# A change to a kernel

A Trainium2 kernel in Tile for eight cores. Each change is traced through the code before it is run; then its result is given, and at the end why.

## The inputs

From the reference program:

~~~python
D_MODEL = 1024
BATCH = 1
SEQ = 512
DEPTH = 2
CHUNK = 64
HEAD_DIM = 64
ROPE_THETA = 10000.0
EPS = 1e-6
NEG = -1e30
SWA_WINDOW = 128
SWA_CHUNKS = SWA_WINDOW // CHUNK
SWA_Q_HEADS = 8
SWA_KV_HEADS = 2
SWA_GROUP = SWA_Q_HEADS // SWA_KV_HEADS
SWA_WIDTH = SWA_Q_HEADS * HEAD_DIM
SWA_KV_WIDTH = SWA_KV_HEADS * HEAD_DIM
SSM_WIDTH = 256
SSM_GROUP_CH = 16
SSM_GROUPS = SSM_WIDTH // SSM_GROUP_CH
SSM_STATE = 64
SSM_DT_MIN = 1e-3
SSM_DT_MAX = 1e-1
FOX_HEADS = 4
FOX_WIDTH = FOX_HEADS * HEAD_DIM
FOX_BLOCK = 128
MIX_WIDTH = SWA_WIDTH + SSM_WIDTH + FOX_WIDTH
D_FF = 2816
IN_SIZES = (SWA_WIDTH, SWA_KV_WIDTH, SWA_KV_WIDTH, SSM_WIDTH, FOX_WIDTH, FOX_WIDTH, FOX_WIDTH, FOX_HEADS)
IN_WIDTH = sum(IN_SIZES)
IN_SPLITS = tuple(int(s) for s in np.cumsum(IN_SIZES)[:-1])
MIX_SPLITS = (SWA_WIDTH, SWA_WIDTH + SSM_WIDTH)
kernel_name = "hymba_swa_s5_fox_macaron_trunk"
~~~

The reference program's inputs, by name, type and shape, before any split over the cores:

~~~text
x: bfloat16 [1, 512, 1024]
norm_gains: bfloat16 [2, 6, 1024]
ffn1_gate: bfloat16 [2, 1024, 2816]
ffn1_up: bfloat16 [2, 1024, 2816]
ffn1_down: bfloat16 [2, 2816, 1024]
w_in: bfloat16 [2, 1024, 1796]
swa_sinks: bfloat16 [2, 8]
ssm_lambda_re: bfloat16 [2, 16, 64]
ssm_lambda_im: bfloat16 [2, 16, 64]
ssm_log_dt: bfloat16 [2, 16]
ssm_b_re: bfloat16 [2, 16, 64, 16]
ssm_b_im: bfloat16 [2, 16, 64, 16]
ssm_c_re: bfloat16 [2, 16, 16, 64]
ssm_c_im: bfloat16 [2, 16, 16, 64]
ssm_d: bfloat16 [2, 256]
ssm_glu_w: bfloat16 [2, 256, 256]
ssm_glu_b: bfloat16 [2, 256]
fox_f_bias: bfloat16 [2, 4]
mix_norm_gain: bfloat16 [2, 1024]
w_out: bfloat16 [2, 1024, 1024]
ffn2_gate: bfloat16 [2, 1024, 2816]
ffn2_up: bfloat16 [2, 1024, 2816]
ffn2_down: bfloat16 [2, 2816, 1024]
~~~

## The kernel

This version passes the check below. Parts that the changes do not touch are left out, as marked.

~~~python
import contextlib
import heapq
import math
import ml_dtypes
import numpy as np
from concourse import mybir
import concourse.bass as bass
BF = mybir.dt.bfloat16
F32 = mybir.dt.float32
AF = mybir.ActivationFunctionType
ALU = mybir.AluOpType
AX = mybir.AxisListType
W8 = ("core_a", "core_b", "hbm")
G8 = [list(range(8))]
EPS = 1e-6
NEG = -1e30
MAGIC = 12582912.0
DEPTH = 2
FT = (128, 128, 96)
class Tasks:
    HOP = 0.16
    def __init__(self, banks):
        self.free = {}
        self.now = 0.0
        self.heap = []
        self.n = 0
        self.wants = {}
        self.banks = banks
        self.bank_queue = []
    def spawn(self, gen, t=None):
        ev = Event()
        self._push(self.now if t is None else t, gen, ev)
        return ev
    def _push(self, t, gen, ev, late=0):
        self.n += 1
        heapq.heappush(self.heap, (t, late, self.n, gen, ev))
    def run(self):
        while self.heap:
            t, _, _, gen, ev = heapq.heappop(self.heap)
            self.now = t
            if gen in self.wants:
                f = self.free.get(self.wants[gen], 0.0)
                if f > t + 1e-6:
                    self._push(f, gen, ev, 1)
                    continue
                del self.wants[gen]
            try:
                y = next(gen)
            except StopIteration:
                ev.fire(self, t)
                continue
            if isinstance(y, Event):
                if y.time is None:
                    y.waiters.append((t, gen, ev))
                else:
                    self._push(max(t, y.time), gen, ev)
            elif y == "bank":
                if self.banks:
                    self.banks -= 1
                    self._push(t, gen, ev)
                else:
                    self.bank_queue.append((t, gen, ev))
            elif y == "free":
                if self.bank_queue:
                    t2, g2, e2 = self.bank_queue.pop(0)
                    self._push(max(t, t2), g2, e2)
                else:
                    self.banks += 1
                self._push(t, gen, ev)
            elif isinstance(y, str):
                self.wants[gen] = y
                self._push(t, gen, ev, 1)
            elif isinstance(y, Lock):
                if y.held:
                    y.queue.append((t, gen, ev))
                else:
                    y.held = True
                    self._push(t, gen, ev)
            else:
                for eng, dur in y:
                    if eng is not None:
                        t = max(t, self.free.get(eng, 0.0))
                        self.free[eng] = t + dur
                        t += self.HOP
                    t += dur
                self._push(t, gen, ev)
        assert not self.bank_queue
class Lock:
    def __init__(self):
        self.held = False
        self.queue = []
    def release(self, tasks):
        self.held = bool(self.queue)
        if self.queue:
            t, gen, ev = self.queue.pop(0)
            tasks._push(max(t, tasks.now), gen, ev)
class Event:
    def __init__(self):
        self.time = None
        self.waiters = []
    def fire(self, tasks, t):
        self.time = t
        for t2, gen, ev in self.waiters:
            tasks._push(max(t, t2), gen, ev)
def input_shard_spec():
    spec = {
# ... lines 107 to 150 left out
def kernel(tc, ins, outs):
# ... lines 152 to 158 left out
    with contextlib.ExitStack() as es:
# ... lines 160 to 162 left out
        ps = es.enter_context(tc.psum_pool(name="ps", bufs=1))
        tasks = Tasks(8)
        heavy = Lock()
        def bank(shape, dt=F32, name="bank"):
            return ps.tile(list(shape), dt, tag="bank", bufs=8, name=name)
        def wk(shape, dt, name, s, bufs=1):
            return work.tile(list(shape), dt, tag=f"{name}_{s}", name=name, bufs=bufs)
        def fl(t):
            return t[:].rearrange("p a b -> p (a b)")
        def r8(ap):
            return ap.rearrange("p (r f) -> p r f", r=8)
# ... lines 174 to 176 left out
        ident_t = const.tile([128, 128], BF, name="ident")
        pair_t = const.tile([128, 128], F32, name="pair")
        grow = const.tile([128, 128], BF, name="grow")
        h = [const.tile([128, 2, 128], F32, name=f"h{s}") for s in range(2)]
        hx = [work.tile([32, 1024], BF, tag=t_, name="hx") for t_ in ("Pf_x", "gst")]
        def load_x(s):
            nc.sync.dma_start(out=hx[s][:], in_=x[0, bass.ds(pid * 32 + s * 256, 32), :])
        grow2 = const.tile([24, 128], BF, name="grow2")
# ... lines 185 to 188 left out
        raw = const.tile([128, 5, 2], BF, name="ssm_raw")
# ... lines 190 to 196 left out
        ones_b = const.tile([128, 128], BF, name="ones_b")
        nc.vector.memset(ones_b[:], 1.0)
        negrow = const.tile([1, 64], BF, name="negrow")
        nc.vector.memset(negrow[:], NEG)
        mhalf = const.tile([128, 4], F32, name="mhalf")
        nc.vector.memset(mhalf[:], -0.5)
        epsv = const.tile([128, 3], F32, name="epsv")
        nc.vector.memset(epsv[:, 0:2], EPS)
        nc.vector.memset(epsv[:, 2:3], 16 * EPS)
        warm = const.tile([33, 4], F32, name="warm")[32:33, :]
        nc.scalar.activation(warm[:], mhalf[32:33, :], AF.Exp)
        ss = [const.tile([128, 4], F32, name=f"ss{s}") for s in range(2)]
        gT = const.tile([128, 96], F32, name="gT")
        gT2 = const.tile([128, 24], F32, name="gT2")
        hglub = const.tile([128, 4], F32, name="hglub")
        gmix = const.tile([128, 2, 8], F32, name="gmix")
        def prep_gains():
            yield "bank"
            gt_ps = bank([128, 96], BF, name="gt_ps")
            nc.tensor.transpose(gt_ps[:], grow[0:96, :], ident[0:96, 0:96])
            nc.vector.tensor_copy(gT[:], gt_ps[:])
            yield "free"
            yield [("pe", 0.1), ("dve", 0.2)]
        def load_gains2():
            nc.sync.dma_start(out=grow2[0:16, 0:64], in_=mg[:, 0:512].rearrange("l (r p) -> l r p", p=64))
            nc.sync.dma_start(out=grow2[0:8, 64:128], in_=mg[:, 768:1024].rearrange("l (r p) -> l r p", p=64))
            nc.sync.dma_start(out=grow2[16:20, :], in_=mg[:, 512:768].rearrange("l (k p) -> l k p", p=128))
            nc.sync.dma_start(out=grow2[20:24, :], in_=ins["ssm_glu_b"].rearrange("l (k p) -> l k p", p=128))
        def prep_gains2():
            yield "bank"
            gt_ps = bank([128, 24], BF, name="gt_ps")
            nc.tensor.transpose(gt_ps[:], grow2[:], ident[0:24, 0:24])
            nc.vector.tensor_copy(gT2[:], gt_ps[:])
            yield "free"
            nc.vector.tensor_scalar(hglub[:], gT2[:, 20:24], 0.5, None, ALU.mult)
            for l in range(2):
                nc.vector.tensor_copy(gmix[0:64, l, :], gT2[0:64, 8 * l:8 + 8 * l])
                nc.vector.tensor_copy(
                    gmix[64:128, l, :].rearrange("p (d t) -> p d t", t=2),
                    gT2[64:128, 4 * l:4 + 4 * l].unsqueeze(2).to_broadcast([64, 4, 2]),
                )
            yield [("pe", 0.1), ("dve", 0.2)]
        def gpre(l, i):
            return gT[:, (l * 6 + i) * 8:(l * 6 + i) * 8 + 8]
        last_loads = []
        load_after = []
        def load(free=False, **kw):
            d = nc.sync.dma_start(**kw)
            if not free:
                tc.add_manual_dep(
                    d.ins, load_after.pop() if load_after else last_loads[-2].ins.name,
                    mybir.DependencyInfo(mybir.DependencyClass.Sync, mybir.DependencyReason.DATA),
                    reason="few weight loads in flight",
                )
            last_loads.append(d)
        def load_gpost(l, i):
            gp = wp.tile([128, 2, 128], BF, name=f"gpost{l}{i}")
# ... lines 254 to 269 left out
        def load_ffn(l, f, free=False):
            w = {}
            for nm in ("gate", "up"):
                w[nm] = wp.tile([128, 8, 352], BF, name=f"w_{nm}{l}{f}")
            for k0, k1 in ((0, 3), (3, 6), (6, 8)):
                for nm in ("gate", "up"):
                    src = ins[f"{f}_{nm}"][l].rearrange("(k p) c -> p k c", p=128)
                    load(out=w[nm][:, k0:k1], in_=src[:, k0:k1], free=free)
            w["load_down"] = lambda: load_down(w, l, f)
            return w
        def load_down(w, l, f):
            wd = wp.tile([128, 3, 1024], BF, name=f"w_down{l}{f}")
            for t in range(3):
                m = FT[t]
                load(out=wd[0:m, t], in_=ins[f"{f}_down"][l, t * 128:t * 128 + m])
            w["down"] = wd
        def load_mix(l):
            w = {}
            wi = wp.tile([128, 8, 417], BF, name=f"w_in{l}")
# ... lines 289 to 302 left out
            glu = wp.tile([128, 2, 256], BF, name=f"glu{l}")
            load(out=glu[:], in_=ins["ssm_glu_w"][l].rearrange("(k p) d -> p k d", p=128))
            wo = wp.tile([128, 8, 1024], BF, name=f"w_out{l}")
# ... lines 306 to 311 left out
            wob = wp.tile([128, 2, 1024], BF, name=f"w_outb{l}")
# ... lines 313 to 319 left out
        def mix_state():
            w = {n: Event() for n in ("decay", "ssm", "swa", "fox")}
            w["KS"] = work.tile([64, 512], BF, name="KS")
            w["KF"] = work.tile([128, 512], BF, name="KF")
            w["V"] = work.tile([128, 4, 128], BF, name="V")
            w["Vsw"] = work.tile([128, 4, 64], BF, name="Vsw")
            w["lf"] = work.tile([128, 4], F32, name="lf")
            w["lft"] = work.tile([128, 1], F32, name="lft")
            w["gst"] = work.tile([128, 2, 512], BF, tag="gst", name="gst")
            nc.gpsimd.memset(w["KF"][64:128, :], 0.0)
            nc.gpsimd.memset(w["Vsw"][64:128, 0, :], 0.0)
            return w
        bb = const.tile([128, 2, 2, 16], BF, name="ssm_bb")
        cb = const.tile([32, 2, 2, 64], BF, name="ssm_cb")
        draw = const.tile([128, 2, 2], BF, name="draw")
        def load_ssm():
            q = nc.sync
            q.dma_start(out=raw[:, 3], in_=ins["swa_sinks"][:, 0].unsqueeze(0).to_broadcast([128, 2]))
            for j, nm in enumerate(("ssm_b_re", "ssm_b_im")):
                q.dma_start(out=bb[:, j], in_=ins[nm].rearrange("l g p c -> (g p) l c"))
            for j, nm in enumerate(("ssm_c_re", "ssm_c_im")):
                q.dma_start(out=cb[:, j], in_=ins[nm].rearrange("l g c p -> (g c) l p"))
            for b in range(4):
                q.dma_start(out=draw[b * 32:(b + 1) * 32, 0], in_=ins["ssm_d"].rearrange("l c -> c l"))
            q.dma_start(out=draw[:, 1], in_=ins["fox_f_bias"][:, 0].unsqueeze(0).to_broadcast([128, 2]))
        def ssm_tiles(l):
            return dict(
                tabA=const.tile([128, 2, 512], BF, name=f"tabA{l}"),
                tabB=const.tile([128, 2, 512], BF, name=f"tabB{l}"),
                mag=const.tile([128, 1], F32, name=f"mag{l}"),
                sc=const.tile([128, 16], F32, name=f"ssm_sc{l}"),
                bT=const.tile([128, 2, 128], BF, name=f"bT{l}"),
                cT=const.tile([128, 4, 32], BF, name=f"cT{l}"),
                dcol=const.tile([128, 2], F32, name=f"dcol{l}"),
                dd=const.tile([128, 32], BF, name=f"dd{l}"),
                sink=const.tile([128, 2], F32, name=f"sink{l}"),
            )
        LR, LI, DT, F, T0, T1, NR, NI, DEN, ZR, ZI = range(11)
        def ssm_angles():
            v = nc.vector
            ang = const.tile([128, DEPTH, 2, 48], F32, name="ssm_ang")
            rnd = const.tile([128, DEPTH, 2, 48], F32, name="ssm_rnd")
            for l in range(DEPTH):
                sc, mag = sps[l]["sc"], sps[l]["mag"]
                def c(i):
                    return sc[:, i:i + 1]
                v.tensor_scalar(c(LR), raw[:, 0, l:l + 1], -1e-4, None, ALU.min)
                v.tensor_copy(c(LI), raw[:, 1, l:l + 1])
                nc.scalar.activation(c(DT), raw[:, 2, l:l + 1], AF.Exp)
                nc.scalar.activation(mag[:], c(LR), AF.Exp, scale=c(DT))
                v.tensor_tensor(c(F), c(LI), c(DT), ALU.mult)
                yield [("dve", 0.4), ("act", 0.5)]
                v.tensor_scalar(c(F), c(F), 1.0 / (2 * math.pi), None, ALU.mult)
                v.tensor_scalar(c(T0), c(F), MAGIC, MAGIC, ALU.add, ALU.subtract)
                v.tensor_tensor(c(F), c(F), c(T0), ALU.subtract)
                yield [("dve", 0.3)]
                v.tensor_scalar(ang[:, l, 0], iota[:], c(F), 0.25, ALU.mult, ALU.add)
                v.tensor_scalar(ang[:, l, 1], iota[:], c(F), None, ALU.mult)
                yield [("dve", 0.2)]
            v.tensor_scalar(rnd[:], ang[:], MAGIC, MAGIC, ALU.add, ALU.subtract)
            v.tensor_tensor(ang[:], ang[:], rnd[:], ALU.subtract)
            yield [("dve", 0.5)]
            nc.scalar.activation(trig[:], ang[:], AF.Sin, scale=6.283185)
            yield [("act", 1.6)]
        def ssm_prep(l, sp):
            v = nc.vector
            dcol, sink, mag, tabA, tabB = sp["dcol"], sp["sink"], sp["mag"], sp["tabA"], sp["tabB"]
            sc = sp["sc"]
            def c(i):
                return sc[:, i:i + 1]
            tr = trig[:, l]
            ta = work.tile([128, 32, 16], F32, tag="Pf_x", name="ssm_ta")
            tb = work.tile([128, 32, 16], F32, tag="gst", name="ssm_tb")
            for j in range(2):
                for t, (a_, b_) in ((ta, (0, j)), (tb, (1, 1 - j))):
                    v.tensor_tensor(
                        t[:],
                        tr[:, a_, 0:32].unsqueeze(2).to_broadcast([128, 32, 16]),
                        tr[:, b_, 32:48].unsqueeze(1).to_broadcast([128, 32, 16]),
                        ALU.mult,
                    )
                    yield [("dve", 0.6)]
                v.tensor_tensor(
                    tabA[:, j].rearrange("p (a b) -> p a b", b=16), ta[:], tb[:], ALU.add if j else ALU.subtract
                )
                yield [("dve", 0.6)]
            v.tensor_scalar(tabB[:, 0], tabA[:, 1], -1.0, None, ALU.mult)
            yield [("dve", 0.2)]
            v.tensor_copy(tabB[:, 1], tabA[:, 0])
            yield [("dve", 0.2)]
            po = nc.vector
            po.tensor_tensor(c(NR), mag[:], tr[:, 0, 33:34], ALU.mult)
            po.tensor_tensor(c(NI), mag[:], tr[:, 1, 33:34], ALU.mult)
            po.tensor_tensor(c(T0), c(LR), c(LR), ALU.mult)
            yield [("dve", 0.25)]
            po.tensor_scalar(c(NR), c(NR), -1.0, None, ALU.add)
            po.tensor_tensor(c(T1), c(LI), c(LI), ALU.mult)
            po.tensor_tensor(c(DEN), c(T0), c(T1), ALU.add)
            yield [("dve", 0.25)]
            v.reciprocal(c(DEN), c(DEN))
            po.tensor_tensor(c(T0), c(NR), c(LR), ALU.mult)
            po.tensor_tensor(c(T1), c(NI), c(LI), ALU.mult)
            po.tensor_tensor(c(ZR), c(T0), c(T1), ALU.add)
            yield [("dve", 0.25)]
            po.tensor_tensor(c(T0), c(NR), c(LI), ALU.mult)
            po.tensor_tensor(c(T1), c(NI), c(LR), ALU.mult)
            po.tensor_tensor(c(ZI), c(T1), c(T0), ALU.subtract)
            yield [("dve", 0.25)]
            po.tensor_tensor(c(ZR), c(ZR), c(DEN), ALU.mult)
            po.tensor_tensor(c(ZI), c(ZI), c(DEN), ALU.mult)
            yield [("dve", 0.25)]
            bt = work.tile([128, 2, 16], F32, name="ssm_bt")
            bblk = work.tile([128, 2, 32], BF, name="ssm_bblk")
            bblk4 = work.tile([128, 2, 4, 32], BF, name="ssm_bblk4")
            nc.gpsimd.memset(bblk[:], 0.0)
            v.tensor_scalar(bt[:, 0], bb[:, 1, l], c(ZI), None, ALU.mult)
            v.tensor_scalar(bt[:, 1], bb[:, 0, l], c(ZI), None, ALU.mult)
            yield [("dve", 0.3)]
            for g in range(2):
                p = slice(g * 64, (g + 1) * 64)
                v.scalar_tensor_tensor(bblk[p, 0, g * 16:(g + 1) * 16], bb[p, 0, l], sc[p, ZR:ZR + 1], bt[p, 0], ALU.mult, ALU.subtract)
                v.scalar_tensor_tensor(bblk[p, 1, g * 16:(g + 1) * 16], bb[p, 1, l], sc[p, ZR:ZR + 1], bt[p, 1], ALU.mult, ALU.add)
            yield [("dve", 0.4)]
            v.tensor_copy(bblk4[:], bblk[:].unsqueeze(2).to_broadcast([128, 2, 4, 32]))
            yield [("dve", 0.2)]
            bT, cT = sp["bT"], sp["cT"]
            nc.gpsimd.memset(cT[:], 0.0)
            for j in range(2):
                yield "bank"
                pt = bank([128, 128], BF, name="bT_ps")
                nc.tensor.transpose(pt[:], bblk4[:, j].rearrange("p b c -> p (b c)"), ident)
                yield [("pe", 0.1)]
                v.tensor_copy(bT[:, j, :], pt[:])
                yield "free"
                yield "bank"
                pt = bank([64, 32], BF, name="cT_ps")
                nc.tensor.transpose(pt[:], cb[:, j, l, :], ident[0:32, 0:32])
                yield [("pe", 0.1)]
                for g in range(2):
                    cs = slice(g * 16, (g + 1) * 16)
                    p = slice(g * 64, (g + 1) * 64)
                    v.tensor_copy(cT[p, 2 * j, cs], pt[:, cs])
                    v.tensor_scalar(cT[p, 2 * j + 1, cs], pt[:, cs], -1.0, None, ALU.mult)
                yield "free"
                yield [("dve", 0.4)]
        def ssm_skip(l, sp):
            v = nc.vector
            dcol, sink = sp["dcol"], sp["sink"]
            v.tensor_copy(dcol[:], draw[:, :, l])
            sp["fb"] = dcol[:, 1:2]
            v.tensor_scalar(sp["dd"][:], same, dcol[:, 0:1], None, ALU.mult)
            v.tensor_copy(sink[:, 0:1], raw[:, 3, l:l + 1])
            v.tensor_scalar(sink[:, 1:2], raw[:, 3, l:l + 1], 8.0, None, ALU.mult)
            yield [("dve", 0.4)]
        def sum_h(s):
            junk = wk([128, 256], BF, "junk", "x", 2)
            nc.scalar.activation(junk[:], fl(h[s]), AF.Square, accum_out=ss[s][:, 3:4])
            yield [("act", 0.4)]
            nc.vector.tensor_scalar(ss[s][:, 3:4], ss[s][:, 3:4], 256 * EPS, None, ALU.add)
            yield [("dve", 0.07)]
        def first_norm(s):
            yield from sum_h(s)
            yield "bank"
            st = bank([128, 1], F32, name="st0")
            nc.tensor.matmul(st[:], pair, ss[s][:, 3:4], start=True, stop=True)
            yield [("pe", 0.1)]
            vv = wk([128, 1], F32, "v", s)
            nc.vector.tensor_copy(vv[:], st[:])
            yield "free"
            yield [("dve", 0.07)]
            r = wk([128, 1], F32, "r2", s)
            nc.gpsimd.tensor_tensor(r[:], vv[:], mhalf[:, 0:1], ALU.pow)
            yield [("pool", 0.5)]
            return r
        def post_norm(z, free_z, gp, scale, eps, s, last=False):
            junk = wk([128, 256], BF, "junk", "x", 2)
            nc.scalar.activation(junk[:], fl(z), AF.Square, accum_out=ss[s][:, 0:1])
            yield [("act", 0.36)]
            zg = wk([128, 256], F32, "zg", s)
            nc.vector.tensor_tensor(zg[:], fl(z), fl(gp), ALU.mult)
            if free_z:
                yield "free"
            yield "bank"
            st = bank([128, 4], F32, name="st")
            nc.tensor.matmul(st[:, 0:1], pair, ss[s][:, 0:1], start=True, stop=True)
            yield [("pe", 0.1)]
            vv = wk([128, 1], F32, "v", s)
            nc.vector.tensor_scalar(vv[:], st[:, 0:1], scale, eps, ALU.mult, ALU.add)
            yield [("dve", 0.07)]
            r = wk([128, 1], F32, "r", s)
            nc.gpsimd.tensor_tensor(r[:], vv[:], mhalf[:, 0:1], ALU.pow)
            if last:
                yield "free"
                yield [("pool", 0.5)]
                hb = wk([128, 2, 128], BF, "xn", s)
                nc.vector.scalar_tensor_tensor(fl(hb), zg[:], r[:], fl(h[s]), ALU.mult, ALU.add)
                yield [("dve", 0.35)]
                return hb
            junk2 = wk([128, 256], BF, "junk", "x", 2)
            nc.scalar.activation(junk2[:], zg[:], AF.Square, accum_out=ss[s][:, 2:3])
            junk3 = wk([128, 256], BF, "junk3", "x")
            nc.vector.tensor_tensor_reduce(junk3[:], zg[:], fl(h[s]), 2.0, 0.0, ALU.mult, ALU.add, ss[s][:, 1:2])
            yield [("act", 0.36)]
            nc.tensor.matmul(st[:, 1:4], pair, ss[s][:, 1:4], start=True, stop=True)
            yield [("pe", 0.1)]
            vv = wk([128, 5], F32, "v2", s)
            nc.scalar.copy(vv[:, 0:3], st[:, 1:4])
            yield "free"
            nc.vector.scalar_tensor_tensor(vv[:, 3:4], vv[:, 1:2], r[:], vv[:, 0:1], ALU.mult, ALU.add)
            nc.vector.scalar_tensor_tensor(vv[:, 4:5], vv[:, 3:4], r[:], vv[:, 2:3], ALU.mult, ALU.add)
            yield [("dve", 0.3)]
            r2 = wk([128, 1], F32, "r2", s)
            nc.gpsimd.tensor_tensor(r2[:], vv[:, 4:5], mhalf[:, 0:1], ALU.pow)
            nc.vector.scalar_tensor_tensor(fl(h[s]), zg[:], r[:], fl(h[s]), ALU.mult, ALU.add)
            yield [("pool", 0.5)]
            return r2
        def gather(r, g, s, first=False):
            xn = wk([128, 2, 128], BF, "xn", s)
            nc.vector.tensor_scalar(fl(xn), fl(h[s]), r[:], None, ALU.mult)
            yield [("dve", 0.25)]
            yield "bank"
            pT = bank([128, 2, 128], BF, name="pT")
            for j in range(2):
                nc.tensor.transpose(pT[:, j], xn[:, j], ident)
            yield [("pe", 0.25)]
            xT = wk([128, 8, 32], BF, "xT", s)
            made = nc.vector.tensor_tensor(
                xT[:].rearrange("p (q j) r -> p j q r", j=2), pT[:].rearrange("p j (q r) -> p j q r", q=4),
                g.rearrange("p (q j) -> p j q", j=2).unsqueeze(3).to_broadcast([128, 2, 4, 32]), ALU.mult,
            )
            yield "free"
            if first and s == 1:
                load_after.append(made.ins.name)
                load_rest()
            yield [("dve", 0.35)]
            e = wk([128, 8, 8, 32], BF, "big", s, 2)
            with tc.collective(replica_groups=G8, shared_outs=[e[:]], sems=1, stream=f"s{s}") as cc:
                cc.remote_dma_broadcast_einops(e[:], xT[:], remote_sem=cc.sems[0], repeat="R p k f -> S p R k f")
                cc.wait_inc(cc.sems[0], 16, acquire=[e[:]])
            if not first:
                tasks.spawn(sum_h(s))
            yield [(None, 2.9)]
            return e
        def ffn(e, w, s, last=False):
            hids = []
            dones = []
            yield heavy
            for t in range(3):
                m = FT[t]
                yield "bank"
                gu = bank([128, 2, 256], name="gu")
                for j, nm in enumerate(("gate", "up")):
                    for k in range(8):
                        if k % 4 == 0:
                            yield "pe"
                        nc.tensor.matmul(r8(gu[0:m, j]), w[nm][:, k, t * 128:t * 128 + m], e[:, :, k, :], start=k == 0, stop=k == 7)
                        if k % 4 == 3:
                            yield [("pe", 0.53), (None, -Tasks.HOP)]
                th = wk([128, 256], F32, "th", "x", 2)
                nc.scalar.activation(th[0:m], gu[0:m, 0], AF.Tanh, scale=0.5)
                hid = wk([128, 256], BF, f"hid{t}", s)
                def act(th=th, gu=gu, hid=hid, m=m):
                    yield [("act", 0.3)]
                    nc.vector.scalar_tensor_tensor(th[0:m], th[0:m], 1.0, gu[0:m, 0], ALU.add, ALU.mult)
                    yield [("dve", 0.35)]
                    nc.vector.tensor_tensor(hid[0:m], th[0:m], gu[0:m, 1], ALU.mult)
                    yield "free"
                    yield [("dve", 0.35)]
                done = tasks.spawn(act())
                dones.append(done)
                hids.append(hid)
            yield dones[1]
            zs = wk([128, 8, 8, 32], BF, "big", s, 2)
            zr = wk([128, 8, 8, 32], BF, "big", s, 2)
            zts = {}
            def down(dp, ts):
                if dp not in zts:
                    yield "bank"
                    zts[dp] = bank([128, 2, 256], name="zt")
                for t in ts:
                    yield "pe"
                    for d2 in range(2):
                        dt = (dp * 2 + d2) % 4 * 2 + dp // 2
                        m = FT[t]
                        nc.tensor.matmul(
                            zts[dp][:, d2], w["down"][0:m, t, dt * 128:(dt + 1) * 128], hids[t][0:m],
                            start=t == 0 and d2 == 0, stop=t == 2 and d2 == 1, skip_group_check=True,
                        )
                    yield [("pe", 0.265), (None, -Tasks.HOP)]
            yield from down(0, (0, 1))
            yield from down(1, (0, 1))
            yield done
            for dp in range(4):
                yield from down(dp, (2,) if dp < 2 else (0, 1, 2))
                zt = zts[dp]
                dst = zs[:, :, 2 * dp:2 * dp + 2, :]
                src = zt[:].rearrange("p d (r f) -> p r d f", r=8)
                def copy(dst=dst, src=src, dp=dp):
                    if dp % 2 == 0:
                        nc.scalar.copy(dst, src)
                        yield "free"
                        yield [("act", 0.5)]
                    else:
                        nc.vector.tensor_copy(dst, src)
                        yield "free"
                        yield [("dve", 0.6)]
                done = tasks.spawn(copy())
            heavy.release(tasks)
            yield done
            with tc.collective(replica_groups=G8, shared_outs=[zr[:]], sems=1, stream=f"s{s}") as cc:
                cc.remote_dma_broadcast_einops(zr[:], zs[:], remote_sem=cc.sems[0], rearrange="R p S k f -> S p R k f")
                cc.wait_inc(cc.sems[0], 16, acquire=[zr[:]])
            yield [(None, 2.9)]
            yield "bank"
            z = bank([128, 2, 128], F32, name="z")
            for g in range(2):
                for r in range(8):
                    nc.tensor.matmul(z[:, g], zr[:, r, 4 * g:4 * g + 4, :].rearrange("p k f -> p (k f)"), ident, start=r == 0, stop=r == 7)
            yield [("pe", 1.05)]
            return (yield from post_norm(z, True, w["gpost"], 4.0, 16 * EPS, s, last))
        def mixer(e, w, sp, st_, s):
            wi = w["in"]
            cols = slice(s * 256, (s + 1) * 256)
            KF, KS, V, Vsw, lf, gst = (st_[n] for n in ("KF", "KS", "V", "Vsw", "lf", "gst"))
            att = wk([128, 8, 32], BF, "att", s)
            attR = wk([128, 8, 32], BF, "attR", s)
            yR = wk([32, 8, 32], BF, "yR", s)
            ev = {n: Event() for n in ("decay", "v", "qkf")}
            def proj(dst, lo, n):
                for k in range(8):
                    if k % 4 == 0:
                        yield "pe"
                    nc.tensor.matmul(r8(dst), wi[:, k, lo:lo + n], e[:, :, k, :], start=k == 0, stop=k == 7)
                    if k == 3:
                        yield [("pe", 0.53), (None, -Tasks.HOP)]
                yield [("pe", 0.53)]
            def decay(pv):
                t = wk([128, 2], F32, "ft", s)
                nc.scalar.activation(t[:], pv[:, :, 128], AF.Abs, bias=sp["fb"])
                nc.scalar.activation(t[:], t[:], AF.Exp, scale=-1.0)
                xs = wk([128, 2], F32, "xs", s)
                nc.vector.tensor_scalar(xs[:], pv[:, :, 128], sp["fb"], 0.0, ALU.add, ALU.min)
                yield [("act", 0.4)]
                y = wk([128, 2], F32, "fy", s)
                nc.vector.tensor_scalar(y[:], t[:], LN[2], LN[1], ALU.mult, ALU.add)
                yield [("dve", 0.07)]
                nc.vector.tensor_tensor(y[:], y[:], t[:], ALU.mult)
                yield [("dve", 0.07)]
                nc.vector.scalar_tensor_tensor(y[:], y[:], LN[0], t[:], ALU.add, ALU.mult)
                yield [("dve", 0.07)]
                ey = wk([128, 2], F32, "fe", s)
                nc.scalar.activation(ey[:], y[:], AF.Exp, scale=-1.0)
                nc.vector.scalar_tensor_tensor(xs[:], y[:], -1.0, xs[:], ALU.add, ALU.subtract)
                yield [("act", 0.15)]
                nc.vector.scalar_tensor_tensor(t[:], t[:], 1.0, ey[:], ALU.add, ALU.mult)
                yield [("dve", 0.07)]
                l2 = slice(2 * s, 2 * s + 2)
                nc.vector.tensor_tensor(lf[:, l2], t[:], xs[:], ALU.add)
                yield [("dve", 0.07)]
                n = 2 + s
                if s == 0:
                    nc.gpsimd.tensor_tensor(st_["lft"][:], lf[:, 0:1], lf[:, 1:2], ALU.add)
                hl = wk([128, 2, 3], BF, "fhl", s)
                nc.vector.tensor_copy(hl[:, 0, 0:2], lf[:, l2])
                if s:
                    yield st_["decay"]
                    nc.vector.tensor_copy(hl[:, 0, 2:3], st_["lft"][:])
                    nc.vector.tensor_tensor(hl[:, 1, 2:3], st_["lft"][:], hl[:, 0, 2:3], ALU.subtract)
                nc.vector.tensor_tensor(hl[:, 1, 0:2], lf[:, l2], hl[:, 0, 0:2], ALU.subtract)
                yield [("dve", 0.2)]
                yield "bank"
                cs = bank([1, 256], name="cs")
                mm = [(0, cs[:], cum[:])]
                if s:
                    mm.append((2, cs[:], cum[:, 128:256].unsqueeze(1).to_broadcast([128, 2, 128])))
                mm.append((1, cs[:, 128:256], cum[:, 0:128]))
                for i_, (c_, o_, r_) in enumerate(mm):
                    for q in range(2):
                        nc.tensor.matmul(
                            o_, hl[:, q, c_:c_ + 1], r_, start=i_ == 0 and q == 0,
                            stop=i_ == len(mm) - 1 and q == 1, skip_group_check=True,
                        )
                yield [("pe", 0.26 * n)]
                nc.scalar.copy(KF[64:65, cols], cs[:])
                yield [("act", 0.26)]
                nc.vector.tensor_tensor(KF[96:97, cols], cs[:], KF[64:65, cols], ALU.subtract)
                yield "free"
                yield [("dve", 0.35)]
            def ssm(uT):
                if s:
                    yield st_["ssm"]
                yield "bank"
                pbu = bank([128, 2, 256], name="pbu")
                for j in range(2):
                    nc.tensor.matmul(pbu[:, j], sp["bT"][:, j, :], uT[:], start=True, stop=True)
                yield [("pe", 0.27)]
                bu = wk([128, 2, 256], BF, "bu", "x")
                if s:
                    yield "act"
                nc.scalar.copy(fl(bu), fl(pbu))
                yield "free"
                yield [("act", 0.5)]
                gin = wk([128, 2, 256], BF, "gin", "x")
                tabs = (sp["tabA"], sp["tabB"])
                def rotate(j, eng, name, dur):
                    pr = wk([128, 2, 256], BF, "pr", "x", 2)
                    eng.tensor_tensor(pr[:], bu[:], tabs[j][:, :, cols], ALU.mult)
                    eng.tensor_tensor(gin[:, j], pr[:, 0], pr[:, 1], ALU.add)
                    yield [(name, dur)]
                    init = 0.0 if s == 0 else gst[:, j, 255:256]
                    if s:
                        yield "dve"
                    nc.vector.tensor_tensor_scan(gst[:, j, cols], sp["mag"][:].to_broadcast([128, 256]), gin[:, j], init, ALU.mult, ALU.add)
                    yield [("dve", 0.6)]
                e_rot = tasks.spawn(rotate(1, nc.gpsimd, "pool", 1.7))
                yield from rotate(0, nc.vector, "dve", 0.6)
                yield e_rot
                yield "bank"
                py = bank([32, 256], name="py")
                nc.tensor.matmul(py[:], sp["dd"][:], uT[:], start=True, stop=False)
                for j, tab in enumerate(tabs):
# ... lines 741 to 745 left out
                    for i in range(2):
                        nc.tensor.matmul(py[:], sp["cT"][:, 2 * j + i, :], pr[:, i, :], start=False, stop=j == 1 and i == 1)
                yield [("pe", 0.27)]
                ys = wk([32, 8, 32], BF, "ys", s)
# ... lines 750 to 753 left out
                if s == 0:
                    st_["ssm"].fire(tasks, tasks.now)
                yield [("act", 0.26)]
                with tc.collective(replica_groups=G8, shared_outs=[yR[:]], sems=1, stream=f"y{s}") as cc:
# ... lines 758 to 796 left out
            def swa(pab, qk):
# ... lines 798 to 809 left out
                QS = wk([64, 256], BF, "QS", "x")
# ... lines 811 to 818 left out
                S = bank([128, 2, 128], name="S")
# ... lines 820 to 837 left out
                P = wk([128, 2, 128], BF, "P", "x")
# ... lines 839 to 857 left out
                PT = wk([128, 2, 128], BF, "PT", "x")
# ... lines 859 to 876 left out
            def fox(QF):
# ... lines 878 to 931 left out
                        if s:
                            yield "dve"
                        nc.vector.tensor_copy(fl(att)[64:128, 0:128], oT[:])
                        yield "free"
                        yield [("dve", 0.3)]
                    else:
                        if s:
                            yield "act"
                        nc.scalar.copy(fl(att)[64:128, 128:256], oT[:])
                        yield "free"
                        yield [("act", 0.25)]
                for jj in range(2):
                    ends.append(tasks.spawn(half(jj)))
                for x_ in ends:
                    yield x_
            sqb = wk([128, 2, 32], BF, "sqb", s)
            bg = wk([128, 2, 32], BF, "bg", s)
            yield heavy
            yield "bank"
            pv = bank([128, 2, 129], name="pv")
            for j in range(2):
                yield "pe"
                for k in range(8):
                    for b in range(4):
                        nc.tensor.matmul(pv[b * 32:(b + 1) * 32, j, :], e[:, 4 * j + b, k, :], wi[:, k, 256:385], start=k == 0, stop=k == 7)
                yield [("pe", 0.55), (None, -Tasks.HOP)]
            def keep_v():
                yield [(None, Tasks.HOP)]
                nc.scalar.copy(V[:, 2 * s:2 * s + 2], pv[:, :, 0:128])
                e_decay = tasks.spawn(decay(pv))
                e_decay.waiters.append((0.0, fire(ev["decay"]), Event()))
                if s == 0:
                    e_decay.waiters.append((0.0, fire(st_["decay"]), Event()))
                yield [("act", 0.3)]
                yield "free"
                nc.gpsimd.tensor_copy(Vsw[0:64, 2 * s:2 * s + 2], V[0:64, 2 * s:2 * s + 2, 64:128])
                lo = 1 if s == 0 else 2
                nc.gpsimd.tensor_copy(Vsw[64:128, lo:2 * s + 2], V[64:128, lo - 1:2 * s + 1, 64:128])
                yield [("pool", 0.6)]
            e_v = tasks.spawn(keep_v())
            e_v.waiters.append((0.0, fire(ev["v"]), Event()))
            yield "bank"
            pc = bank([128, 256], name="pc")
            yield "pe"
            for k in range(2):
                for b in range(4):
                    nc.tensor.matmul(r8(pc[b * 32:(b + 1) * 32]), wi[:, 2 * b + k, 385:417], e[:, :, 2 * b + k, :], start=k == 0, stop=k == 1)
            yield [("pe", 0.27)]
            uT = wk([128, 256], BF, "uT", s)
            nc.scalar.copy(uT[:], pc[:])
            yield "free"
            e_ssm = tasks.spawn(ssm(uT), tasks.now + 0.35)
            yield "bank"
            pb = bank([128, 256], name="pb")
            yield from proj(pb[:], 128, 128)
            QF = wk([128, 256], BF, "QF", s)
            nc.gpsimd.memset(QF[64:128, :], 0.0)
            nc.gpsimd.memset(QF[64:65, :], 1.0)
            nc.gpsimd.memset(QF[96:97, :], 1.0)
            nc.scalar.copy(QF[0:64, :], pb[0:64, :])
            nc.scalar.copy(KF[0:64, cols], pb[64:128, :])
            yield "free"
            e_fox = tasks.spawn(fox(QF))
            if s == 0:
                e_fox.waiters.append((0.0, fire(st_["fox"]), Event()))
            yield "bank"
            pab = bank([128, 2, 256], name="pab")
            yield from proj(pab[:, 0], 0, 128)
            qk = wk([128, 256], BF, "qk", s)
            nc.scalar.copy(qk[:], pab[:, 0])
            e_swa = tasks.spawn(swa(pab, qk), tasks.now + 0.4)
            if s == 0:
                e_swa.waiters.append((0.0, fire(st_["swa"]), Event()))
            heavy.release(tasks)
            yield e_fox
            yield e_swa
            with tc.collective(replica_groups=G8, shared_outs=[attR[:]], sems=1, stream=f"s{s}") as cc:
                cc.remote_dma_broadcast_einops(attR[:], att[:], remote_sem=cc.sems[0], rearrange="R p S f -> S p R f")
                cc.wait_inc(cc.sems[0], 16, acquire=[attR[:]])
            yield [(None, 1.6)]
            sqa = wk([128, 8, 32], BF, "sqa", s)
            nc.scalar.activation(sqa[:], attR[:], AF.Square)
            ag = wk([128, 8, 32], BF, "ag", s)
            nc.vector.tensor_tensor(ag[:], attR[:], w["gmix"].unsqueeze(2).to_broadcast([128, 8, 32]), ALU.mult)
            yield [("dve", 0.35)]
            yield "bank"
            yield "bank"
            pa_, pc_ = (bank([128, 2, 128], name="po") for _ in range(2))
            def q4(ap):
                return ap.rearrange("p (q g d) -> p q g d", g=2, q=4)
            for r in range(8):
                for q in range(4):
                    nc.tensor.matmul(pa_[q * 32:(q + 1) * 32], ag[0:64, r, :], q4(w["out"][0:64, r])[:, q], start=r == 0, stop=r == 7)
                    if r % 2 == 0:
                        nc.tensor.matmul(pc_[q * 32:(q + 1) * 32], ag[64:128, r, :], q4(w["out"][64:128, r // 2])[:, q], start=r == 0, stop=r == 6)
                if r % 4 == 3:
                    yield [("pe", 0.8), (None, -Tasks.HOP)]
            yield e_ssm
            yield "bank"
            st = bank([128, 4], F32, name="mst")
            for r in range(8):
                for q in range(4):
                    nc.tensor.matmul(st[q * 32:(q + 1) * 32, 0:2], sqa[:, r, :], ind[:, 0:2] if r % 2 == 0 else ind[:, 2:4], start=r == 0, stop=r == 7)
            for kt in range(2):
                for q in range(4):
                    nc.tensor.matmul(st[q * 32:(q + 1) * 32, 2:3], sqb[:, kt, :], ind[:, 4:5], start=kt == 0, stop=kt == 1)
            yield [("pe", 0.5)]
            rr = wk([128, 3], F32, "rr", s)
            nc.vector.tensor_tensor(rr[:], st[:, 0:3], epsv[:], ALU.add)
            yield "free"
            rp = wk([128, 3], F32, "rp", s)
            nc.gpsimd.tensor_tensor(rp[:], rr[:], mhalf[:, 0:3], ALU.pow)
            yield "bank"
            pb_ = bank([128, 2, 128], name="po")
            for kt in range(2):
                for q in range(4):
                    nc.tensor.matmul(pb_[q * 32:(q + 1) * 32], bg[:, kt, :], q4(w["outb"][:, kt])[:, q], start=kt == 0, stop=kt == 1)
            yield [("pe", 0.27), (None, 0.8)]
            m1 = wk([128, 2, 128], F32, "m1", s)
            nc.scalar.activation(fl(m1), fl(pa_), AF.Copy, scale=rp[:, 0:1])
            yield "free"
            yield [("act", 0.35)]
            nc.vector.scalar_tensor_tensor(fl(m1), fl(pc_), rp[:, 1:2], fl(m1), ALU.mult, ALU.add)
            yield "free"
            yield [("dve", 0.35)]
            nc.vector.scalar_tensor_tensor(fl(m1), fl(pb_), rp[:, 2:3], fl(m1), ALU.mult, ALU.add)
            yield "free"
            yield [("dve", 0.35)]
            return (yield from post_norm(m1, False, w["gpost"], 1.0, EPS, s))
        def fl3(ap):
            return ap.rearrange("p a b -> p (a b)")
        def fire(event):
            event.fire(tasks, tasks.now)
            return
            yield
        tb = const.tile([128, bf_np.shape[1]], BF, name="tb")
        cos, sin = tb[:, 0:512], tb[:, 512:1024]
        perm = tb[:, 1024:1152]
        causal = tb[:, 1152:1280]
        restack = tb[:, 1280:1792].rearrange("p (r m) -> p r m", r=4)
        ind = tb[:, 1792:1800]
        cum = tb[:, 1800:2056]
        same = tb[:, 2056:2088]
        LN = (0.98745183, -0.40840113, 0.11463015)
        W = [[], []]
        W[0].append(load_ffn(0, "ffn1", True))
        def load_rest():
            W[0][0]["load_down"]()
            load_ssm()
            load_gains2()
            load(out=tb[:], in_=bf_dram[:, :])
            for l in range(DEPTH):
                if l:
                    W[l].append(load_ffn(l, "ffn1"))
                    W[l][-1]["load_down"]()
                W[l].append(load_mix(l))
                W[l].append(load_ffn(l, "ffn2"))
                W[l][-1]["load_down"]()
            for l in range(DEPTH):
                for w, g in zip(W[l], gposts[l]):
                    w["gpost"] = g
        gposts = [[], []]
        builds = []
        for l in range(DEPTH):
            for j, i in enumerate((1, 3, 5)):
                g, b = load_gpost(l, i)
                gposts[l].append(g)
                builds.append(b)
        iota = const.tile([128, 48], F32, name="iota")
        nc.gpsimd.iota(iota[:, 0:32], [[16, 32]], base=0, channel_multiplier=0, allow_small_or_imprecise_dtypes=True)
        nc.gpsimd.iota(iota[:, 32:48], [[1, 16]], base=0, channel_multiplier=0, allow_small_or_imprecise_dtypes=True)
        trig = const.tile([128, DEPTH, 2, 48], F32, name="trig")
        sps = [ssm_tiles(l) for l in range(DEPTH)]
        state = []
        def prep():
            yield from builds[0]()
            start = tasks.now
            yield from plain(part0)
            yield [(None, max(start + 11.0 - tasks.now, 0))]
            yield from prep_gains2()
            yield from plain(ssm_skip(0, sps[0]))
            yield from builds[1]()
            prep_done.fire(tasks, tasks.now)
            yield mixed
            yield from builds[2]()
            yield from plain(part1)
            yield from plain(ssm_skip(1, sps[1]))
            for b in builds[3:]:
                yield from b()
        def plain(part):
            for y in part:
                yield y
                if isinstance(y, list):
                    yield "dve"
        mixed = Event()
        part0, part1 = (ssm_prep(l, sps[l]) for l in range(DEPTH))
        prep_done = Event()
        states = {}
        def stream(s):
            for q in range(4):
                cp = nc.vector.tensor_copy if q % 2 else nc.scalar.copy
                cp(h[s][q * 32:(q + 1) * 32], hx[s][:].rearrange("r (q g d) -> r q g d", g=2, q=4)[:, q])
            yield [("act", 0.5)]
            r = yield from first_norm(s)
            e = yield from gather(r, gpre(0, 0), s, True)
            if s == 0:
                tasks.spawn(prep())
            for l in range(DEPTH):
                while len(W[l]) < 3:
                    yield [(None, 0.1)]
                w1, wm, w2 = W[l]
                r = yield from ffn(e, w1, s)
                e = yield from gather(r, gpre(l, 2), s)
                yield prep_done
                if l not in states:
                    states[l] = mix_state()
                r = yield from mixer(e, wm, sps[l], states[l], s)
                if s == 1 and l == 0:
                    mixed.fire(tasks, tasks.now)
                e = yield from gather(r, gpre(l, 4), s)
                r = yield from ffn(e, w2, s, l + 1 == DEPTH)
                if l + 1 < DEPTH:
                    e = yield from gather(r, gpre(l + 1, 0), s)
                else:
                    hb = r
                    oe = wk([128, 8, 2, 128], BF, "big", s, 2)
                    with tc.collective(replica_groups=G8, shared_outs=[oe[:]], sems=1, stream=f"s{s}") as cc:
                        cc.remote_dma_broadcast_einops(oe[:], hb[:], remote_sem=cc.sems[0], repeat="R p g d -> S p R g d")
                        cc.wait_inc(cc.sems[0], 16, acquire=[oe[:]])
                    ov = out[0, s * 256:(s + 1) * 256].rearrange("(r w) (q f) -> q w r f", r=8, q=4)
                    for q in range(4):
                        eng = nc.sync if s == 0 or q % 2 == 0 else nc.scalar
                        eng.dma_start(out=ov[q], in_=oe[q * 32:(q + 1) * 32].rearrange("p r g d -> p r (g d)"))
        E = mybir.EngineType
        with tc.manual_schedule(engines={E.PE, E.Activation, E.DVE}):
            tasks.spawn(prep_gains(), 2.5)
            tasks.spawn(stream(0), 1.0)
            tasks.spawn(stream(1), 3.0)
            tasks.spawn(ssm_angles(), 3.2)
            tasks.run()
~~~

## The check

Each version is built for the chip and then run in the instruction-level simulator with its race detector on. The run must end, and the outputs must be finite and agree with the reference within bounds. A version can fail by a data race, a semaphore race, a deadlock, NaN or inf, wrong values, a read of memory that it has not written, or a refusal by the build. The simulator fills memory that was never written with NaN and refuses most reads of bytes that still belong to an earlier tile. Tile gives a tile its slot at its first write; tiles of one tag take their slots in the order in which the code first writes them, while other ready work may be reordered; a deadlock over slots is found when the kernel is built. The race detector takes semaphore waits and drains, with what follows from them, as order. Queue order serves between TensorE's matmuls and transposes, except in the row-tile case below; on another engine it does not order a compute instruction's write after an earlier compute instruction's read, whatever the distance. It also counts as data races, when nothing orders them, two engines on one PSUM bank and 32-partition quadrant, reads included; two matmuls from different row tiles of one tiling mode into one bank and quadrant; and two Pool instructions in which different Q7 cores both read or both write the same 16 partitions, the cores being counted from each operand's start partition. A wait on an engine's compute instruction covers its earlier compute instructions. Most reads of SBUF or PSUM bytes last written under another tensor's name are refused, padding included.

## Change 1, to the kernel above

~~~diff
--- before.py
+++ after.py
@@ -548,6 +548,8 @@
                 g.rearrange("p (q j) -> p j q", j=2).unsqueeze(3).to_broadcast([128, 2, 4, 32]), ALU.mult,
             )
             yield "free"
+            if first and s == 0:
+                angles.append(tasks.spawn(ssm_angles()))
             if first and s == 1:
                 load_after.append(made.ins.name)
                 load_rest()
@@ -1104,8 +1106,9 @@
         sps = [ssm_tiles(l) for l in range(DEPTH)]
         state = []
         def prep():
-            yield from builds[0]()
             start = tasks.now
+            tasks.spawn(builds[0](), start + 3.0)
+            yield angles[0]
             yield from plain(part0)
             yield [(None, max(start + 11.0 - tasks.now, 0))]
             yield from prep_gains2()
@@ -1126,6 +1129,7 @@
         mixed = Event()
         part0, part1 = (ssm_prep(l, sps[l]) for l in range(DEPTH))
         prep_done = Event()
+        angles = []
         states = {}
         def stream(s):
             for q in range(4):
@@ -1167,5 +1171,4 @@
             tasks.spawn(prep_gains(), 2.5)
             tasks.spawn(stream(0), 1.0)
             tasks.spawn(stream(1), 3.0)
-            tasks.spawn(ssm_angles(), 3.2)
             tasks.run()
~~~

### Trace

1. The diff, hunk by hunk.
 - `gather`: when `first and s == 0`, `ssm_angles()` is spawned after `yield "free"`, and its Event goes into `angles`.
 - `prep`: `start` is taken first. `builds[0]()` becomes a separate task at `start + 3.0`, and `yield angles[0]` precedes `part0`.
 - `angles = []` is added beside `states`.
 - The spawn of `ssm_angles()` at 3.2 is removed.
 - Tiles reached: `sc`, `mag`, `ssm_ang`, `ssm_rnd`, `trig`, the gpost tiles and the bank tag. No shape, index or semaphore is edited.

2. Can `angles[0]` be indexed while the list is empty? `stream(0)` runs `e = yield from gather(r, gpre(0, 0), s, True)`, and only afterwards `tasks.spawn(prep())`. The append lies inside that gather, ahead of its `yield [("dve", 0.35)]` and `yield [(None, 2.9)]`. The list therefore holds one Event when `prep` first resumes. Other gathers pass `first=False`, and stream 1 has `s == 1`, so one append is made.

3. Does the Event wake `prep`? `spawn` returns `ev`, and the StopIteration branch calls `ev.fire(self, t)`. With `time` None, `prep` joins `waiters`; with a time set, it is pushed at `max(t, y.time)`. Both ways work, and `ssm_angles` requests no bank, lock or Event that could hold it up.

4. Is `trig` written in the trace before it is read? The writer is `nc.scalar.activation(trig[:], ang[:], AF.Sin, scale=6.283185)`, the last instruction of `ssm_angles`. The readers are in `ssm_prep`, through `tr = trig[:, l]`. `part0` starts only after the Event, and `part1` follows it within `prep`. The same Event covers `mag`, `c(LR)` and `c(LI)` for l = 0 and 1. ACT-to-DVE order then follows from the recorded write and read of `trig`.

5. Are the inputs of `ssm_angles` ready at its later point? `iota` is written outside any task, before `tasks.run()`. It reads `raw[:, 0..2]`; `load_ssm` writes `raw[:, 3]`, disjoint bytes. The loads of columns 0 to 2 are in omitted lines, and the spawn only moves later in the trace.

6. Could `part0` now read `bb` or `cb` before `load_ssm` is traced? Stream 0 reaches its spawn at about 1.0 + 0.5 + 0.4 + 0.07 + 0.1 + 0.07 + 0.5 + 0.25 + 0.25 plus hops, near 4.5. Stream 1 starts at 3.0 and reaches `load_rest()` near 6.5 to 7. `prep` starts near 4.5 + 0.35 + 2.9, about 7.9. The angles end near 10: two trips of about 1.4, then 0.5 and 1.6, plus hops. `part0` then spends six products and sums at 0.6 each, with further steps, before `bb[:, 1, l]`, about 16. The loads come first by several microseconds. `prep_gains2` waits until `start + 11`, near 19, so `grow2` is loaded too.

7. Do tags `Pf_x` and `gst` invite a slot cycle? `hx` holds them first; both streams copy `hx` at once, at 1.0 and 3.0. `ssm_ta` is first written after the Event, near 10, so its predecessor's readers are already traced. `mix_state` takes `gst` only after `prep_done`, which still follows `part0`.

8. Is gpost for layer 0 built before `post_norm` reads it? `prep` and the first `ffn` start together, near 7.9. Gate and up for stream 0 take 3 × 4 × 0.53 = 6.4. Down takes 12 × 0.265 = 3.2, then come 2.9 and 1.05 before `nc.vector.tensor_tensor(zg[:], fl(z), fl(gp), ALU.mult)`. That read falls beyond `start + 13`, while the build starts at `start + 3`. `builds[1]` comes after `start + 11`. The body of `build` is left out, so its length and work tags cannot be read.

9. Can the concurrent build exhaust PSUM? Each printed task takes its tile after `yield "bank"`, against a count of 8, and yields `"free"` after tracing the last reader. A build overlapping `part0` can only queue. A reused slot waits on readers already traced.

10. Engine legality: the moved instructions keep their operands. A Sin among Tanh and Square on ACT changes table loads; the Trainium skill's page on ScalarE activation LUTs says the compiler back end places a load before each activation that needs one, so this costs time only.

11. No fault appears in the printed lines. The riskiest access is the read of `trig` in `part0`, closed by `yield angles[0]`; next is the gpost read, closed by about ten microseconds of margin. What remains uncertain is the unseen `build`. The forecast is a pass.

Verdict before the run: it passes the check (chance of passing: 88 in 100).

### Result

The version passed the check.

## Why change 1 passed

A near version read memory that it had not written, or went out of bounds:

~~~text
concourse.bass_interp.WorkerFailure: Worker process crashed during simulation: 2 (exit code 1), 3 (exit code 1), 5 (exit code 1), 6 (exit code 1), 7 (exit code 1), 8 (exit code 1)
Worker 2 raised RuntimeError: Attempt to read data for sbuf tensor gpost01_156 (id: 32) accessed memory that's uninitialized
(The other workers' errors are in this exception's `raised`, and on stderr.)
~~~

From that version to this one:

~~~diff
--- before.py
+++ after.py
@@ -1108,7 +1108,7 @@
         def prep():
             start = tasks.now
+            tasks.spawn(builds[0](), start + 3.0)
             yield angles[0]
             yield from plain(part0)
-            yield from builds[0]()
             yield [(None, max(start + 11.0 - tasks.now, 0))]
             yield from prep_gains2()
~~~

The most fragile spot is the order in which `builds[0]` and the first `post_norm` are traced. `Tasks` decides that order with modelled times, and Tile records dependencies by it. A read of gpost traced before its write therefore has no earlier write to depend on. That rule comes from the code and the language's dependency tracking; the message shows its effect.

`prep` now blocks on `yield angles[0]` and then runs all of `part0`. The line that keeps the build early is `tasks.spawn(builds[0](), start + 3.0)`, a task independent of `prep`. The first `ffn` starts at about the same modelled time as `prep`. Its 12 × 0.53, 12 × 0.265, 2.9 and 1.05 put `nc.vector.tensor_tensor(zg[:], fl(z), fl(gp), ALU.mult)` beyond `start + 13`, over ten units after the build starts.

The near version instead had `yield from builds[0]()` behind `part0`. Recounted without contention, `part0` then ends around `start + 14`, and that read, with the waits for `done`, the last copy and the Square, comes about `start + 15.4`. Contention for DVE, to which `plain` gives way, and the left-out steps of the build come on top of `start + 14`; the printed lines do not say how much each adds. Its run stopped on `gpost01_156` as uninitialized: layer 0, index 1, the tile of `builds[0]`. The reader is likely this `zg` product, as the message does not name it. The other moved data, `trig`, `mag` and `sc`, are covered by the Event that fires after the Sin is traced.

On a chip. No chip run of this version is shown, and a pass in the simulator leaves that open.

The trace in hindsight. The forecast was right. Step 8 decided it: it compared the build's `start + 3` with the read beyond `start + 13`.

Step 6 is false in three numbers. "The angles end near 10": 4.42 plus 4.9 of durations and ten hops of 0.16 gives about 10.9. "`bb[:, 1, l]`, about 16": six steps of 0.76, two of 0.36 and five of 0.41 give about 18.3. "`prep_gains2` waits until `start + 11`, near 19": `part0` ends later, about 21.8, so the filler is zero. All three move later, so its conclusion stands. Step 7 repeats the first number, "near 10"; `ssm_ta` is first written near 10.9, still after the copies of `hx` are traced.

Step 8 rested on the left-out `build`; the pass settles that doubt for this schedule.

To carry over. When a change puts a long task or an Event ahead of a generator that writes a tile, compare the modelled time of that write with the first traced read, because Tile takes its dependencies from that order.
